# A change to a kernel

A Trainium2 kernel in raw Bass. Each change is traced through the code before it is run; then its result is given, and at the end why.

## The inputs

From the reference program:

~~~python
D_MODEL = 1024
BATCH = 1
SEQ = 512
DEPTH = 2
CHUNK = 64
Q_BLOCK = 128
D_MIX = D_MODEL
N_GROUPS = 4
GROUP_WIDTH = D_MIX // N_GROUPS
HEAD_DIM = 64
GROUP_HEADS = GROUP_WIDTH // HEAD_DIM
MLA_Q_LORA = D_MODEL // 4
MLA_KV_LORA = D_MODEL // 8
MLA_NOPE = HEAD_DIM
MLA_ROPE = HEAD_DIM // 2
MLA_V = HEAD_DIM
ROPE_BASE = 10000.0
DIFF_QK = HEAD_DIM // 2
IDX_HEADS = 8
IDX_DIM = 32
TOPK_MAX = 256
CONV_WIDTH = 3
NUM_BUCKETS = 32
MAX_DISTANCE = 128
N_BIAS_HEADS = 2 * GROUP_HEADS + GROUP_HEADS
NORM_EPS = 1e-6
NEG = -1e30
IN_COLS = sum(w for _, w in IN_SPLITS)
DEPTH_2 = 1
MIX_WIDTH = D_MODEL
N_HEADS = MIX_WIDTH // HEAD_DIM
N_HEADS_B = N_HEADS // 4
N_HEADS_A = N_HEADS - N_HEADS_B
WIDTH_A = N_HEADS_A * HEAD_DIM
WIDTH_B = N_HEADS_B * HEAD_DIM
DILATED_PATTERNS = ((128, 1), (512, 4), (2048, 16))
DIL_BLOCK = 128
MOBA_BLOCK = 256
MOBA_TOPK = 3
MOBA_QCHUNK = 64
N_MEM = 256
CROSS_HEADS = 4
CROSS_HEAD_DIM = D_MODEL // CROSS_HEADS
REL_BUCKETS = 32
def setup_inputs(seed=0):
    out = dict(first_inputs(seed))
    for name, value in second_inputs(seed + 1).items():
        if name != "x":
            out[name + "_2"] = value
    return out
def setup_inputs(seed=0):
    import zlib
    import numpy as np
    out = dict(_drawn_inputs(seed))
    spreads = {}
    factors = {'mla_qa_g': 8.0,
     'mla_kva_g': 7.48,
     'g_out_b_2': 3.321,
     'g_cross_2': 8.0,
     'g_mem_2': 8.0,
     'g_ffn2_2': 3.751}
    for name, (base, spread) in spreads.items():
        noise = np.random.default_rng([zlib.crc32(name.encode()), seed]).standard_normal(out[name].shape)
        drawn = base * np.exp(spread * noise) if base else spread * noise
        out[name] = __import__('jax').numpy.asarray(drawn.astype(out[name].dtype))
    for name, factor in factors.items():
        out[name] = (out[name] * factor).astype(out[name].dtype)
    return out
~~~

## The kernel

This version passes the check below. Parts that the changes do not touch are left out, as marked.

~~~python
from contextlib import ExitStack
import numpy as np
import concourse.bass as bass
from concourse import mybir
P = 128
S = 512
D = 1024
KC = D // P
NT = S // P
NQB = S // P
DEPTH = 2
CHUNK = 64
TOPK = S // 4
D_FF = 2816
FC = D_FF // P
# ... lines 16 to 37 left out
G_FFN1, G_MIX, G_OUT, G_CROSS, G_MEM, G_FFN2, G_FINAL, G_FIRST = range(0, 64, 8)
# ... lines 39 to 57 left out
FFN_JOBS = 2 * FC + KC
# ... lines 59 to 72 left out
FINAL_JOB = FFN2_JOB + FFN_JOBS
# ... lines 74 to 83 left out
R_NORM, R_LATENT, R_SUBLN, LAYER_ROOTS = 0, 1, 2, 3
R_FIRST, R_MIX, R_MEM, R_HEADS, R_CROSS, R_FFN2, R_FINAL = range(DEPTH * LAYER_ROOTS, DEPTH * LAYER_ROOTS + 7)
N_FIRST, N_MIX, N_CROSS, N_FFN2, N_FINAL = range(DEPTH, DEPTH + 5)
# ... lines 87 to 115 left out
def build(nc, x, wstream, params, gains, tab1, tab2, hot1, hot2, rope, ident_in, mem, lines1, lines2, out):
    ctx = ExitStack()
    with ctx:
# ... lines 119 to 123 left out
        def over(name, of, shape, word=0):
            return nc.alloc_sbuf_tensor_at(name, shape, F32, offset=place[of] + 4 * word)
        def sem(name):
            return ctx.enter_context(nc.semaphore(name))
        def bank(name):
            return ctx.enter_context(nc.psum_tensor(name, [P, S], F32))
        proj = [bank("proj0"), bank("proj1")]
        score = [bank("score0"), bank("score1")]
        turned = [bank("turned0"), bank("turned1")]
        opsum = [bank("o0"), bank("o1")]
# ... lines 134 to 136 left out
        xT = sb("xT", [P, KC, S])
        hhi = sb("hhi", [P, KC, S])
        hlo = sb("hlo", [P, KC, S])
        yT = sb("yT", [P, KC, S])
        ylo = over("ylo", "yT", [P, KC, S])
        R = sb("R", [P, S])
        ident = sb("ident", [P, P])
# ... lines 144 to 149 left out
        ms = sb("ms", [P, 16])
        prob = sb("prob", [P, 4, S])
# ... lines 152 to 156 left out
        pT = sb("pT", [P, 2, S])
        tanh = sb("tanh", [P, 2, S])
        tmp = sb("tmp", [P, 2, S])
# ... lines 160 to 171 left out
        bias1 = view(N_B1 + 1, S)
        qidxT, kidxT, widx = view(2, S), view(S), view(NT, 8)
        qA, kA, krope = view(4, S), view(4, S), view(2, S)
        ropes = view(2, S)
        cqn, ckvn = qidxT, kidxT
        bqT, bkT, cqT, ckT = view(2, S), view(2, S), view(2, S), view(2, S)
        vA, vBC = view(NT, 4 * HD), view(NT, 8 * HD)
        dBC = view(4, S)
        dB, dC = dBC[:, 0:2, :], dBC[:, 2:4, :]
        dU = tmp
        index = view(NQB - 1, S)
        relu = dBC
        cbias = view(4, S)
# ... lines 185 to 194 left out
        bias2 = view(N_B2 + 1, S)
        qT2, kT2, v2 = view(2, S), view(2, S), view(2, S)
# ... lines 197 to 200 left out
        o2sq = memnat[:, :, 0:S]
        ckT2, cv2, cqT2 = view(KC, MEM), view(2, D), view(KC, S)
        at[0] = at2
        onat = view(NT, D)
        assert ARENA - 2 * FC * S >= B2_EARLY * S
        inner_hi = over("inner_hi", "arena", [P, FC, S], ARENA - 2 * FC * S)
        inner_lo = over("inner_lo", "arena", [P, FC, S], ARENA - FC * S)
# ... lines 208 to 211 left out
        x_loaded, consts_loaded, par_loaded = sem("x_loaded"), sem("consts_loaded"), sem("par_loaded")
# ... lines 213 to 216 left out
        job_done = sem("job_done")
        job_free = [sem("job_free0"), sem("job_free1")]
        sq_ready, sq_added, sum_done = sem("sq_ready"), sem("sq_added"), sem("sum_done")
        mean_ready, root_ready = sem("mean_ready"), sem("root_ready")
# ... lines 221 to 238 left out
        turn_done, turn_out, pv_done = sem("turn_done"), sem("turn_out"), sem("pv_done")
        o_free = [sem("o_free0"), sem("o_free1")]
        oBsq_ready, y_done = sem("oBsq_ready"), sem("y_done")
        y_hi, y_ready = sem("y_hi"), sem("y_ready")
        ffn_step, inner_done, inner_split = sem("ffn_step"), sem("inner_done"), sem("inner_split")
        inner_ready = sem("inner_ready")
# ... lines 245 to 251 stand in the diff
        def sqg_of(c):
            return sqg[0 if c == 0 else 4 if c == KC - 1 else 1 + (c - 1) % 3]
        GATE_JOB = list(range(J_GAB, J_GAB + 4)) + list(range(J_GCD, J_GCD + 4))
        SPREAD_NO = {r: 2 * DEPTH + n for n, r in enumerate((R_FIRST, R_MIX, R_HEADS, R_CROSS, R_FFN2))}
        spread = [tmp[:, :, :].rearrange("p a b -> p (a b)").rearrange("p (a b) -> p a b", b=P),
# ... lines 257 to 263 left out
        def wait_out(eng, L, *jobs):
            for j in jobs:
                eng.wait_ge(job_free[bank_of(j)], uses(L, j) + 1)
        def wait_out2(eng, *jobs):
            for j in jobs:
                eng.wait_ge(job_free[j % 2], j // 2 + 1)
        def slot_used(eng, n):
            for at, j0, parts in ((FFN1_AT, FFN1_JOB, 0), (FFN2_AT, FFN2_JOB, 2 * KC)):
                if at <= n < at + 2 * FC:
                    eng.wait_ge(job_done, j0 + n - at + 1)
                    return
                m = n - at - 2 * FC
                if 0 <= m < 3 * KC:
                    if m % 3 < 2:
                        eng.wait_ge(part_done, parts + m // 3 * 2 + m % 3 + 1)
                    else:
                        eng.wait_ge(job_done, j0 + 2 * FC + m // 3 + 1)
                    return
            if n < KV_AT:
                what = (("Q", "K", "VT")[(n - PAIR_AT) % 3], (n - PAIR_AT) // 3)
            elif n < MIXOUT_AT:
                what = ("KV", n - KV_AT)
            else:
                what = (("OUT", "CQ", "CO")[(n - MIXOUT_AT) // KC], (n - MIXOUT_AT) % KC)
# ... lines 288 to 293 stand in the diff
            for n, (tab, hot, heads) in enumerate(((tab1, hot1, N_B1), (tab2, hot2, N_B2))):
                sp.dma_start(tabbuf[0:34, n, 0:heads], tab).then_inc(tab_loaded[n], 16)
                sp.dma_start(hotbuf[0:34, n, :], hot).then_inc(tab_loaded[n], 16)
            sp.wait_ge(x_loaded, 16 * NT)
            for s in range(RING):
                sp.dma_start(ring[:, s, :], wstream[s]).then_inc(wload[s], 16)
            for n, (heads, lines) in enumerate(((N_B1, lines1), (N_B2, lines2))):
                wait_out2(sp, BIAS_JOB + 2 * n, BIAS_JOB + 2 * n + 1)
                sp.dma_start(lines, linebuf[0:heads, n, :]).then_inc(line_saved, 16)
            sp.wait_ge(line_saved, 32)
            sp.wait_ge(job_done, PRE_JOBS)
            for h in range(N_B1):
                sp.dma_start(bias1[:, h, :], bass.AP(lines1.tensor, h * FW, [[1, P], [1, S]])).then_inc(bias1_loaded, 16)
            sp.dma_start(ropes[HD:HD + 32, :, :], rope).then_inc(bias1_loaded, 16)
            def load(n, s):
                src = wstream[n] if isinstance(n, int) else wstream[bass.ds(n, 1)].rearrange("a p n -> p (a n)")
                sp.dma_start(ring[:, s, :], src).then_inc(wload[s], 16)
            with sp.Fori(0, DEPTH) as L:
                for i in range(LAYER_SLOTS):
                    sp.wait_ge(job_done, layer_job(L, SLOT_JOB[i]) + 1)
                    load(L * LAYER_SLOTS + (i + RING), i % RING)
            def load2(first, last):
                for n in range(first, last):
                    if n + RING < N_SLOTS:
                        slot_used(sp, n)
                        load(n + RING, n % RING)
            def load_ffn(n0, j0):
                with sp.Fori(0, FC // 2) as i:
                    for s in range(4):
                        sp.wait_ge(job_done, i * 4 + (j0 + s + 1))
                        load(i * 4 + (n0 + s + RING), s)
                load2(n0 + 2 * FC, n0 + FFN_SLOTS)
            def load_bias2(heads):
                for h in heads:
                    sp.dma_start(bias2[:, h, :], bass.AP(lines2.tensor, h * FW, [[1, P], [1, S]])).then_inc(bias2_loaded, 16)
            load_bias2(range(B2_EARLY))
            load_ffn(FFN1_AT, FFN1_JOB)
            sp.wait_ge(job_done, FFN1_JOB + FFN_JOBS)
            load_bias2(range(B2_EARLY, N_B2))
# ... lines 333 to 338 stand in the diff
            pool.memset(halves[:, :], 0.0).then_inc(ones_set, 1)
            pool.memset(mhalf[:, :], -0.5).then_inc(ones_set, 1)
            pool.wait_ge(ones_set, 3)
            pool.memset(halves[0:HD, 0:1], 1.0).then_inc(ones_set, 1)
            pool.memset(halves[HD:P, 1:2], 1.0).then_inc(ones_set, 1)
            def root(n):
                pool.tensor_tensor(ms[:, 0:n], ms[:, 0:n], mhalf[:, 0:n], ALU.pow).then_inc(root_ready, 1)
# ... lines 346 to 367 left out
            def layer(L):
                pool.wait_ge(krope_moved, L + 1)
                pool.tensor_tensor(krope[HD:HD + 32, 0, :], krope[HD:HD + 32, 0, :], ropes[HD:HD + 32, 0, :], ALU.mult)\
                    .then_inc(krope_step, 1)
                pool.tensor_tensor(krope[HD:HD + 32, 1, :], krope[HD:HD + 32, 1, :], ropes[HD:HD + 32, 1, :], ALU.mult)\
# ... lines 373 to 393 left out
            with pool.Fori(0, DEPTH - 1) as L:
# ... lines 395 to 397 left out
            layer(DEPTH - 1)
# ... lines 399 to 430 left out
            add_squares(N_FINAL)
            norm_root(len(SPREAD_NO) + 2 * DEPTH)
        @block.tensor
        def _(pe):
            for n, heads in enumerate((N_B1, N_B2)):
                pe.wait_ge(tab_loaded[n], 32)
                for half in range(2):
                    j = BIAS_JOB + 2 * n + half
                    if j >= 2:
                        pe.wait_ge(job_free[j % 2], j // 2)
# ... lines 441 to 445 left out
            for c in range(KC):
                j = XT_JOB + c
                pe.wait_ge(job_free[j % 2], j // 2)
# ... lines 449 to 459 left out
            def norm_sum(n):
# ... lines 461 to 463 left out
                add_squares(turned[0], 0, sq_last).then_inc(sum_done, 1)
# ... lines 465 to 469 left out
            def norm_spread(r):
                pe.wait_ge(spread_ready, r + 1)
                spread_roots(turned[1], spread[0]).then_inc(spread_done, 1)
# ... lines 473 to 496 left out
            with pe.Fori(0, DEPTH) as L:
                def bank_free(j):
                    pe.wait_ge(job_free[bank_of(j)], uses(L, j))
# ... lines 500 to 556 left out
                spread_roots(turned[0], spread[0][:, NT:2 * NT, :]).then_inc(spread_done, 1)
# ... lines 558 to 583 left out
                def scores(a):
# ... lines 585 to 602 left out
                    pe.matmul(score[b][:, 0:W], lhsT, rhs, start=True, stop=True).then_inc(score_done, 1)
# ... lines 604 to 627 left out
                def fill(a):
                    if a in FILL:
                        in_job(FILL[a])
                    if a == SUB_SUM:
                        for pair in range(2):
# ... lines 633 to 635 left out
                            add_squares(proj[bank_of(j)], 0, oBsq[:, pair, :], True, weights=halves[:, :]).then_inc(job_done, 1)
# ... lines 637 to 652 left out
            def bank2(j):
                pe.wait_ge(job_free[j % 2], j // 2)
                return proj[j % 2]
# ... lines 656 to 659 left out
            def h_there(norm):
                def there(k):
                    if k == SUM_CHUNK:
                        norm_sum(norm)
                        if norm == N_FIRST:
# ... lines 665 to 667 left out
                            add_squares(turned[0], NT, sqg_of(KC - 1)).then_inc(sumg_done, 1)
                    pe.wait_ge(h_ready, H_OF[norm] * KC + k + 1)
                return there
            def ffn(j0, n0, norm, r):
                s0 = low_no(n0)
                def up_jobs(i, first=False):
                    for s in range(4):
                        j = j0 + s
                        pe.wait_ge(job_free[j % 2], i * 2 + j // 2)
                        pe.wait_ge(lo_ready, i * 4 + (s0 + s + 1))
                        products(proj[j % 2][:, :], s, s % 2, range(KC), hhi, hlo, chunk_of,
                                 there=h_there(norm) if first and s == 0 else None).then_inc(job_done, 1)
                        if first and s == 0:
                            norm_spread(r)
                            if r == R_FIRST:
                                spread_roots(turned[0], spread[0][:, NT:2 * NT, :]).then_inc(R1_ready, 1)
                up_jobs(0, True)
                with pe.Fori(1, FC // 2) as i:
                    up_jobs(i)
                j1, s1 = j0 + 2 * FC, s0 + 2 * FC
                with pe.Fori(0, 2) as i:
                    for c in range(4):
                        j = j1 + c
                        pe.wait_ge(job_free[j % 2], i * 2 + j // 2)
                        for u in range(3):
                            s = 3 * c + u
                            pe.wait_ge(lo_ready, i * 12 + (s1 + s + 1))
                            blocks = range(8 * u, min(8 * u + 8, FC))
                            if c == 0:
                                pe.wait_ge(inner_ready, (r != R_FIRST) * FC + blocks[-1] + 1)
                            products(proj[j % 2][:, :], s % RING, s % 2, blocks, inner_hi, inner_lo, chunk_of,
                                     first=(u == 0), last=(u == 2)).then_inc(job_done if u == 2 else part_done, 1)
# ... lines 700 to 726 left out
            def scores2(a):
# ... lines 728 to 732 left out
                pe.matmul(score[a % 2][:, 0:width(qb)], qT2[h * HD:(h + 1) * HD, pair % 2, qb * P:(qb + 1) * P],
                          kT2[h * HD:(h + 1) * HD, pair % 2, 0:width(qb)], start=True, stop=True).then_inc(score_done, 1)
            def turn2(g, kbs):
                pe.wait_ge(turn_out, GR2 + g - 1)
                pe.wait_ge(diag_ready, SM2 + g + 1)
                for kb in range(kbs):
                    mm = pe.matmul(turned[g % 2][:, kb * P:(kb + 1) * P], prob[:, g % 4, kb * P:(kb + 1) * P],
                                   diag[:, g % 4, :], start=True, stop=True)
                mm.then_inc(turn_done, 1)
            def pv2(g):
# ... lines 743 to 746 left out
                for kb in range(qb + 1):
                    at_v = kb * P + h * HD
                    mm = pe.matmul(opsum[pair % 2][h * HD:(h + 1) * HD, qb * P:(qb + 1) * P], v2[:, pair % 2, at_v:at_v + HD],
                                   pT[:, g % 2, kb * P:(kb + 1) * P], start=(kb == 0), stop=(kb == qb))
                mm.then_inc(pv_done, 1)
            def kv_job(n):
                j = MIX_JOB["KV", n]
                b = bank2(j)
# ... lines 755 to 778 left out
            add_squares(turned[0], 0, o2sq[:, 0, :], True)
            pe.wait_ge(o2sq_ready, KC - 1)
            add_squares(turned[0], NT, o2sq[:, 1, :])
            pe.wait_ge(o2sq_ready, KC)
            add_squares(turned[0], NT, sq[:, 0, :]).then_inc(o2sum_done, 1)
# ... lines 784 to 786 left out
            spread_roots(turned[1], spread[0][:, 0:NT, :])
            spread_roots(turned[0], spread[0][:, NT:2 * NT, :]).then_inc(spread_done, 1)
# ... lines 789 to 793 left out
            out_jobs("OUT", MIXOUT_AT, KC * DEPTH)
# ... lines 795 to 799 left out
            def scores3(a):
# ... lines 801 to 803 left out
                for i in range(2):
                    mm = pe.matmul(score[a % 2][:, 0:MEM], cqT2[:, 2 * h + i, qb * P:(qb + 1) * P], ckT2[:, 2 * h + i, :],
                                   start=(i == 0), stop=(i == 1))
                mm.then_inc(score_done, 1)
            def pv3(g):
                h, qb = g // 4, g % 4
                pe.wait_ge(turn_out, GR2 + 64 + g + 1)
                for i in range(2):
                    if qb == 0:
                        pe.wait_ge(o_free[i], (PR2 + 8) // 2 + h)
                    for kb in range(2):
                        mm = pe.matmul(opsum[i][:, qb * P:(qb + 1) * P], cv2[:, kb, (2 * h + i) * P:(2 * h + i + 1) * P],
                                       pT[:, g % 2, kb * P:(kb + 1) * P], start=(kb == 0), stop=(kb == 1))
                mm.then_inc(pv_done, 1)
            attend(range(16), [(a, [a]) for a in range(16)], scores3, lambda g: turn2(64 + g, 2), pv3, lambda a: None)
            out_jobs("CO", CO_AT, KC * (DEPTH + 1))
# ... lines 820 to 833 stand in the diff
                act.dma_start(xnat[:, t, :], x[t * P:(t + 1) * P, :]).then_inc(x_loaded, 16)
            act.dma_start(ident[:, :], ident_in).then_inc(consts_loaded, 16)
            act.dma_start(gain[:, :], gains).then_inc(consts_loaded, 16)
            act.dma_start(par[:, :], params[0]).then_inc(par_loaded, 16)
            for n, heads in enumerate((N_B1, N_B2)):
                for half in range(2):
                    j = BIAS_JOB + 2 * n + half
                    act.wait_ge(job_done, j + 1)
                    act.activation(linebuf[0:heads, n, half * (FW // 2):(half + 1) * (FW // 2)],
                                   proj[j % 2][0:heads, 0:FW // 2], ACT.Copy, scale=-1.0).then_inc(job_free[j % 2], 1)
            def square(n, c):
                if 3 <= c < KC - 1:
                    act.wait_ge(sq_added, n * (KC - 2) + max(1, c - 3))
                act.activation(sq[:, c % 3, :] if c < KC - 1 else sq_last, xT[:, c, :], ACT.Square).then_inc(sq_ready, 1)
            def high(src, dst, ready, scale=1.0):
                act.activation(rounded(dst), src, ACT.Copy, scale=scale).then_inc(ready, 1)
            def make_high(s, h, half=None):
                if half is None:
                    high(ring[:, s, :], whi[:, h, :], hi_ready)
                elif half == 0:
                    act.activation(rounded(whi[:, h, 0:SLOT // 2]), ring[:, s, 0:SLOT // 2], ACT.Copy)
                else:
                    high(ring[:, s, SLOT // 2:SLOT], whi[:, h, SLOT // 2:SLOT], hi_ready)
            def make_high2(n, half=None):
                if half != 1:
                    act.wait_ge(wload[n % RING], 16 * (n // RING + 1))
                    slot_used(act, n - 2)
                make_high(n % RING, n % 2, half)
            def high_h(gain_of, n, last_there, second):
                for c in range(KC):
# ... lines 864 to 868 left out
                    high(xT[:, c, :], hhi[:, c, :], hh_ready, gain_of(c))
            def copy_R(spreads):
                act.wait_ge(spread_done, spreads)
                act.activation(R[:, :], turned[1][:, :], ACT.Copy).then_inc(R_ready, 1)
            def softmax_exp(n, i, W):
                act.wait_ge(min_ready, n)
                act.activation(prob[:, i, 0:W], prob[:, i, 0:W], ACT.Exp, bias=negmax[:, i:i + 1], scale=-1.0,
                               accum_out=rowsum[:, i:i + 1]).then_inc(exp_ready, 1)
            def copy_turned(g, W, turns, pvs):
# ... lines 878 to 880 left out
                act.activation(pT[:, g, 0:W], turned[g][:, 0:W], ACT.Copy).then_inc(turn_out, 1)
# ... lines 882 to 886 left out
            with act.Fori(0, DEPTH) as L:
                def take(j):
                    act.wait_ge(job_done, layer_job(L, j) + 1)
                    return proj[bank_of(j)]
                def copy(j, dst, scale=1.0, cols=S):
                    src = take(j)
                    act.activation(dst, src[:, 0:cols], ACT.Copy, scale=scale).then_inc(job_free[bank_of(j)], 1)
                def prepare_after(j, half=None):
                    for i in PREP[j]:
                        if half != 1:
# ... lines 897 to 899 left out
                        make_high(i % RING, i % 2, half)
                act.wait_ge(par_loaded, L * 16 + 16)
# ... lines 902 to 911 left out
                act.activation(krope[HD:HD + 32, 1, :], krope[HD + 32:P, 1, :], ACT.Copy).then_inc(krope_moved, 1)
                prepare_after(J_KROPE)
                copy(J_WIDX, widx[:, :, :].rearrange("p t h -> p (t h)"), cols=8 * NT)
                for n in range(IDX_UNITS):
# ... lines 916 to 919 left out
                    act.activation(relu[:, n % 4, 0:width(qb)], score[n % 2][:, 0:width(qb)], ACT.Relu).then_inc(relu_ready, 1)
# ... lines 921 to 926 left out
                for j in range(J_VT[0], J_GAB):
                    if j in J_VT:
                        prepare_after(j)
                    else:
                        n = J_VN.index(j)
                        src = take(j)
                        act.activation(vBC[:, :, n * P:(n + 1) * P], src[:, :].rearrange("p (t c) -> p t c", c=P), ACT.Copy)\
                            .then_inc(job_free[bank_of(j)], 1)
                def gate(n):
# ... lines 936 to 938 left out
                    act.activation(tanh[:, n % 2, :], yT[:, n, :], ACT.Tanh, scale=0.5).then_inc(tanh_ready, 1)
# ... lines 940 to 945 left out
                for h in range(4):
                    src = take(J_UQ + h)
                    act.activation(qA[0:96, h, :], src[0:96, :], ACT.Copy, scale=-(96 ** -0.5))
                    act.activation(swq[HD:HD + 32, h, :], src[96:P, :], ACT.Copy, scale=-(96 ** -0.5)).then_inc(job_free[bank_of(J_UQ + h)], 1)
                for pair in range(2):
                    src = take(J_UK + pair)
                    act.activation(kA[0:HD, 2 * pair, :], src[0:HD, :], ACT.Copy)
                    act.activation(kA[0:HD, 2 * pair + 1, :], src[HD:P, :], ACT.Copy).then_inc(job_free[bank_of(J_UK + pair)], 1)
                for half in range(2):
                    src = take(J_UV + half)
                    act.activation(vA[:, 2 * half:2 * half + 2, :], src[:, :].rearrange("p (t c) -> p t c", c=256), ACT.Copy)\
                        .then_inc(job_free[bank_of(J_UV + half)], 1)
# ... lines 958 to 986 left out
                act.dma_start(par[:, :], params[bass.ds(L + 1, 1)].rearrange("a p n -> p (a n)")).then_inc(par_loaded, 16)
# ... lines 988 to 1009 left out
            def ffn(j0, n0, f, norm):
                def up_jobs(i):
                    for s in range(2):
                        j = j0 + 2 * s
                        prepare_up(i, 2 * s)
                        act.wait_ge(job_free[j % 2], i * 2 + (j // 2 + 1))
                        act.activation(tanh[:, s, :], tmp[:, s, :], ACT.Tanh, scale=0.5).then_inc(tanh_ready, 1)
                        prepare_up(i, 2 * s + 1)
                        act.wait_ge(inner_done, i * 2 + (f * FC + s + 1))
                        act.activation(rounded(inner_hi[:, bass.ds(i * 2 + s, 1), :].rearrange("p a n -> p (a n)")
                                               if not isinstance(i, int) else inner_hi[:, 2 * i + s, :]),
                                       tmp[:, s, :], ACT.Copy).then_inc(inner_split, 1)
                def prepare_up(i, s):
                    act.wait_ge(wload[(s + 2) % RING], i * 16 + 16 * ((n0 + s + 2) // RING + 1))
                    act.wait_ge(job_done, i * 4 + (j0 + s + 1))
                    make_high((s + 2) % RING, s % 2)
                up_jobs(0)
                with act.Fori(1, FC // 2) as i:
                    up_jobs(i)
                for t in range(3 * KC):
                    n = n0 + 2 * FC + t + 2
                    if n < min(n0 + FFN_SLOTS + 1, N_SLOTS):
                        make_high2(n)
                    if t % 3 == 2:
                        c = t // 3
                        if c < KC - 1:
                            wait_out2(act, j0 + 2 * FC + c)
                            square(norm, c)
            ffn(FFN1_JOB, FFN1_AT, 0, N_MIX)
# ... lines 1039 to 1041 left out
            def kv_copy(n):
                j = MIX_JOB["KV", n]
                act.wait_ge(job_done, j + 1)
                if n < KC:
                    dst, src = ckT2[:, n, :], proj[j % 2][:, 0:MEM]
                else:
                    dst = cv2[:, :, (n - KC) * P:(n - KC + 1) * P]
                    src = proj[j % 2][:, 0:MEM].rearrange("p (t c) -> p t c", c=P)
                act.activation(dst, src, ACT.Copy).then_inc(job_free[j % 2], 1)
            def after_mix(what, n, half=None):
                j = MIX_JOB[what, n]
                if what in ("Q", "K", "VT"):
                    if slot_after(what, n) < KV_AT:
                        make_high2(slot_after(what, n), half)
                    return
                if half == 1:
# ... lines 1058 to 1060 left out
                if what == "MT":
                    act.wait_ge(job_done, j + 1)
                    act.activation(memT[:, n, :], proj[j % 2][:, 0:MEM], ACT.Copy).then_inc(job_free[j % 2], 1)
                    wait_out2(act, j)
                    act.activation(memsq[:, n, :], memT[:, n, :], ACT.Square).then_inc(memsq_ready, 1)
                if what == "VN":
# ... lines 1067 to 1069 left out
                    act.activation(v2[:, n % 2, :], proj[j % 2][:, :], ACT.Copy).then_inc(job_free[j % 2], 1)
            for what in MIX_ORDER[:4 + KC]:
                after_mix(*what)
            def square_heads(c, to):
                act.wait_ge(o_free[c % 2], (PR2 + c) // 2 + 1)
                act.activation(to, yT[:, c, :], ACT.Square).then_inc(o2sq_ready, 1)
            for a in range(64 + LOOK + 2):
# ... lines 1077 to 1081 left out
                for half in range(2):
                    if a - 1 - half in MIX_FILL:
                        after_mix(*MIX_FILL[a - 1 - half], half)
# ... lines 1085 to 1090 left out
            def high_y2(c):
                high(yT[:, c, :], hhi[:, c, :], y_hi)
# ... lines 1093 to 1124 left out
                        high_y2(2 * h + i)
            out_jobs("CO", CO_AT, N_FFN2)
            high_h(lambda c: gain[:, G_FFN2 + c:G_FFN2 + c + 1], N_FFN2, lambda: wait_out2(act, MIX_JOB["CO", KC - 1]),
                   lambda: make_high2(FFN2_AT + 1))
            copy_R(SPREAD_NO[R_FFN2] + 1)
            ffn(FFN2_JOB, FFN2_AT, 1, N_FINAL)
# ... lines 1131 to 1146 stand in the diff
                dve.wait_ge(hi_ready, count)
                dve.tensor_tensor(rounded(wlo[:, s, :]), ring[:, s, :], whi[:, h, :], ALU.subtract).then_inc(lo_ready, 1)
            def make_low2(n):
                make_low(n % RING, n % 2, split_no(n) + 1)
            def low_h(h8, c, gain_ap):
                dve.wait_ge(hh_ready, h8 + (c + 1))
                dve.scalar_tensor_tensor(rounded(hlo[:, c, :]), xT[:, c, :], gain_ap, hhi[:, c, :], ALU.mult, ALU.subtract)\
                    .then_inc(h_ready, 1)
            def low_y(count, c):
                dve.wait_ge(y_hi, count)
                dve.tensor_tensor(rounded(ylo[:, c, :]), yT[:, c, :], hhi[:, c, :], ALU.subtract).then_inc(y_ready, 1)
            def mean_squares(src, parts):
                for to, src_at, n, size in parts:
                    ins = dve.tensor_scalar(ms[:, to:to + n], src[:, src_at:src_at + n], 1.0 / size, EPS, ALU.mult, ALU.add)
                return ins
            def spread_diag(r, to, columns):
                dve.wait_ge(root_ready, r + 1)
                for i, c in enumerate(columns):
                    ins = dve.tensor_scalar(to[:, i, :], ident[:, :], ms[:, c:c + 1], None, ALU.mult)
                return ins
            def norm(n, h8, r, gain_of, second):
                for c in range(SUM_CHUNK + 1):
                    low_h(h8, c, gain_of(c))
                dve.wait_ge(sum_done, n + 1)
                mean_squares(turned[0], ((0, 0, NT, D),)).then_inc(mean_ready, 1)
                for c in range(SUM_CHUNK + 1, KC):
                    low_h(h8, c, gain_of(c))
# ... lines 1174 to 1185 left out
            def row_diag(n, i, extra=None):
                dve.wait_ge(rrow_ready, n)
                if extra is None:
                    dve.tensor_scalar(diag[:, i, :], ident[:, :], rrow[:, i:i + 1], None, ALU.mult).then_inc(diag_ready, 1)
                else:
                    dve.tensor_scalar(diag[:, i, :], ident[:, :], rrow[:, i:i + 1], extra, ALU.mult, ALU.mult)\
                        .then_inc(diag_ready, 1)
            def residual(j_done, j, c, scale):
                dve.wait_ge(job_done, j_done)
                dve.scalar_tensor_tensor(xT[:, c, :], proj[j % 2][:, :], scale, xT[:, c, :], ALU.mult, ALU.add)\
                    .then_inc(job_free[j % 2], 1)
            def scaled(dst, src, factors, scale=1.0):
                if scale == 1.0:
                    return dve.tensor_tensor(dst, src, factors, ALU.mult)
                return dve.scalar_tensor_tensor(dst, src, scale, factors, ALU.mult, ALU.mult)
            for c in range(KC):
                j = XT_JOB + c
                dve.wait_ge(job_done, j + 1)
                dve.tensor_copy(xT[:, c, :], proj[j % 2][:, :]).then_inc(job_free[j % 2], 1)
            dve.wait_ge(consts_loaded, 16 * 2)
            dve.tensor_tensor(gain2[:, :], gain[:, G_FIRST:G_FIRST + KC], gain[:, G_FFN1:G_FFN1 + KC], ALU.mult)\
                .then_inc(gain2_ready, 1)
            make_low(0, 0, 1)
            with dve.Fori(0, DEPTH) as L:
# ... lines 1210 to 1214 left out
                def take(j):
                    dve.wait_ge(job_done, layer_job(L, j) + 1)
                    return proj[bank_of(j)]
                def out_of(j, dst, scale=1.0):
                    scaled(dst, take(j)[:, :], R[:, :], scale).then_inc(job_free[bank_of(j)], 1)
                dve.wait_ge(par_loaded, L * 16 + 16)
                norm(L, L * KC, L * LAYER_ROOTS + R_NORM, lambda c: par[:, P_NORM + c:P_NORM + c + 1],
                     lambda: make_low(1, 1, L * LAYER_SPLIT + 2))
                for i in range(2):
                    a = P_LAM + 64 * i
                    dve.tensor_tensor_reduce(lamtmp[:, 32 * i:32 * i + 32],
                                             par[:, a:a + 32], par[:, a + 32:a + 64], 1.0, 0.0,
                                             ALU.mult, ALU.add, lam[:, i:i + 1]).then_inc(lam_step, 1)
# ... lines 1228 to 1234 left out
                scaled(krope[HD + 32:P, 1, :], src[HD + 32:P, :], R[HD + 32:P, :]).then_inc(job_free[bank_of(J_KROPE)], 1)
                prepare_after(J_KROPE)
                wait_out(dve, L, J_WIDX)
                for n in range(IDX_UNITS):
# ... lines 1239 to 1242 left out
                    if h == 0:
                        dve.tensor_scalar(index[:, qb - 1, 0:W], relu[:, n % 4, 0:W], w, None, ALU.mult).then_inc(idx_added, 1)
                    else:
                        dve.wait_ge(idx_added, L * IDX_UNITS + (n - 2))
                        dve.scalar_tensor_tensor(index[:, qb - 1, 0:W], relu[:, n % 4, 0:W], w, index[:, qb - 1, 0:W],
                                                 ALU.mult, ALU.add).then_inc(idx_added, 1)
# ... lines 1249 to 1278 left out
                mean_squares(turned[0], ((0, 0, NT, 256), (NT, NT, NT, 128))).then_inc(mean_ready, 1)
# ... lines 1280 to 1302 left out
                for qb in range(1, NQB):
                    dve.wait_ge(topk_step, L * steps + (steps - 3 + qb))
                    dve.tensor_scalar(index[:, qb - 1, 0:width(qb)], index[:, qb - 1, 0:width(qb)], TAKEN / 2, NEG,
                                      ALU.is_gt, ALU.mult).then_inc(mask_ready, 1)
                dve.wait_ge(lam_exp, L + 1)
                dve.tensor_tensor(lam[:, 4:5], lam[:, 3:4], lam[:, 2:3], ALU.subtract).then_inc(lam_ready, 1)
                dve.tensor_tensor(lam[:, 6:7], par[:, P_SUBLN:P_SUBLN + 1], par[:, P_LCOMP:P_LCOMP + 1], ALU.mult).then_inc(lam_ready, 1)
# ... lines 1310 to 1313 left out
                for h in range(4):
                    wait_out(dve, L, J_UQ + h)
                    dve.tensor_tensor(qA[r, h, :], qA[r, h, :], ropes[r, 0, :], ALU.mult).then_inc(rope_step, 1)
                    dve.tensor_tensor(swq[r, h, :], swq[r, h, :], ropes[r, 1, :], ALU.mult).then_inc(rope_step, 1)
# ... lines 1318 to 1330 left out
                def o_out(pair6):
                    branch, pair = pair6 // 2, pair6 % 2
                    dve.wait_ge(pv_done, L * LAYER_GR + 8 * (pair6 + 1))
                    if branch == 1:
                        dve.tensor_copy(oB[:, pair, :], opsum[pair6 % 2][:, :]).then_inc(o_free[pair6 % 2], 1)
                    else:
                        c = 2 * branch + pair
                        dve.wait_ge(gate_ready, L * 8 + (c + 1))
                        dve.tensor_tensor(yT[:, c, :], opsum[pair6 % 2][:, :], yT[:, c, :], ALU.mult)\
                            .then_inc(o_free[pair6 % 2], 1)
                def conv(j, part):
# ... lines 1342 to 1344 left out
                    if part == 0:
                        out_of(j, dU[:, i, :])
                        wait_out(dve, L, j)
                        dve.tensor_tensor(dU[:, i, :], dU[:, i, :], dC[:, i, :], ALU.mult).then_inc(conv_step, 1)
                    if part == 1:
                        dve.wait_ge(conv_step, s0 + 1)
                        dve.tensor_scalar(dC[:, i, :], dU[:, i, :], w[2], None, ALU.mult).then_inc(conv_step, 1)
                    if part in (1, 2):
                        late = part
                        dve.wait_ge(conv_step, s0 + (1 + late))
                        dve.scalar_tensor_tensor(dC[:, i, late:S], dU[:, i, 0:S - late], w[2 - late], dC[:, i, late:S],
                                                 ALU.mult, ALU.add).then_inc(conv_step, 1)
                    if part == 3:
                        dve.wait_ge(conv_step, s0 + 4)
                        dve.tensor_tensor(dC[:, i, :], dC[:, i, :], dB[:, i, :], ALU.mult).then_inc(conv_step, 1)
                        dve.wait_ge(gate_ready, L * 8 + (6 + i + 1))
                        dve.wait_ge(conv_step, s0 + 5)
                        dve.tensor_tensor(yT[:, 6 + i, :], dC[:, i, :], yT[:, 6 + i, :], ALU.mult).then_inc(y_done, 1)
# ... lines 1363 to 1366 left out
                for a in range(LAST_STEP):
# ... lines 1368 to 1373 left out
                    if a < LAYER_SM:
                        row_min(a % 4, width(UNITS[a][2]), score[a % 2], bias_of(a))
# ... lines 1376 to 1389 left out
                    if a == SUB_MEAN:
                        for pair in range(2):
                            ins = mean_squares(take(J_SUBLN + pair), ((8 * pair, 0, 2 * NT, HD),))
                            ins.then_inc(job_free[bank_of(J_SUBLN + pair)], 1)
# ... lines 1394 to 1398 left out
                    if a == SUB_OUT:
                        for pair in range(2):
                            j = J_SUBLN + 2 + pair
                            dve.scalar_tensor_tensor(oB[:, pair, :], oB[:, pair, :], lam[:, 6:7], take(j)[:, :],
                                                     ALU.mult, ALU.mult).then_inc(job_free[bank_of(j)], 1)
                            wait_out(dve, L, j)
                            dve.wait_ge(gate_ready, L * 8 + (2 + pair + 1))
                            dve.tensor_tensor(yT[:, 2 + pair, :], oB[:, pair, :], yT[:, 2 + pair, :], ALU.mult).then_inc(y_done, 1)
                    for n, c in enumerate(Y_ORDER):
                        if Y_STEP[c] + 1 == a:
                            low_y(L * KC + (n + 1), c)
                for c in range(KC):
                    residual(layer_job(L, J_OUT + c) + 1, PRE_JOBS + J_OUT + c, c, 0.5)
                    if c < KC - 1:
# ... lines 1413 to 1419 stand in the diff
                        j = j0 + 2 * s
                        c = i * 2 + s
                        dve.wait_ge(job_done, i * 4 + (j + 1))
                        scaled(tmp[:, s, :], proj[j % 2][:, :], R[:, :]).then_inc(job_free[j % 2], 1)
                        if not (first and s == 0):
                            low_inner(c - 1, 1 - s)
                        make_low((2 * s + 2) % RING, 0, i * 4 + (s0 + 2 * s + 3))
                        if first and f == 0:
                            norm_first(4 * s)
                            norm_first(4 * s + 1)
                        dve.wait_ge(tanh_ready, c + (DEPTH * 8 + f * FC + 1))
                        dve.scalar_tensor_tensor(tmp[:, s, :], tanh[:, s, :], 1.0, tmp[:, s, :], ALU.add, ALU.mult)\
                            .then_inc(ffn_step, 1)
                        dve.wait_ge(job_done, i * 4 + (j + 2))
                        dve.wait_ge(ffn_step, c + (f * FC + 1))
                        dve.tensor_tensor(tmp[:, s, :], tmp[:, s, :], proj[(j + 1) % 2][:, :], ALU.mult)\
                            .then_inc(job_free[(j + 1) % 2], 1)
                        dve.wait_ge(job_free[(j + 1) % 2], i * 2 + ((j + 1) // 2 + 1))
                        dve.tensor_tensor(tmp[:, s, :], tmp[:, s, :], R[:, :], ALU.mult).then_inc(inner_done, 1)
                        make_low((2 * s + 3) % RING, 1, i * 4 + (s0 + 2 * s + 4))
                        if first and f == 0:
                            norm_first(4 * s + 2)
                            norm_first(4 * s + 3)
                def low_inner(c, s):
                    dve.wait_ge(inner_split, c + (f * FC + 1))
                    at = (lambda t: t[:, c, :]) if isinstance(c, int) else \
                        (lambda t: t[:, bass.ds(c, 1), :].rearrange("p a n -> p (a n)"))
                    dve.tensor_tensor(rounded(at(inner_lo)), tmp[:, s, :], at(inner_hi), ALU.subtract).then_inc(inner_ready, 1)
                up_jobs(0, True)
                with dve.Fori(1, FC // 2) as i:
                    up_jobs(i)
                low_inner(FC - 1, 1)
                for t in range(3 * KC):
                    n = n0 + 2 * FC + t + 2
                    if n < min(n0 + FFN_SLOTS + 1, N_SLOTS):
                        make_low2(n)
# ... lines 1456 to 1461 stand in the diff
            mean_squares(turned[0], ((0, 0, NT, D),))
            dve.tensor_scalar(ms[:, NT:2 * NT], turned[0][:, NT:2 * NT], 1.0 / D, None, ALU.mult).then_inc(meang_step, 1)
            dve.wait_ge(meang_step, 1)
            dve.scalar_tensor_tensor(ms[:, NT:2 * NT], ms[:, 0:NT], EPS, ms[:, NT:2 * NT], ALU.mult, ALU.add)\
                .then_inc(mean_ready, 1)
            for c in range(SUM_CHUNK + 1, KC):
# ... lines 1468 to 1470 left out
            dve.wait_ge(R_ready, DEPTH + 1)
            def norm_first(c):
                dve.wait_ge(R1_ready, 1)
                dve.scalar_tensor_tensor(xT[:, c, :], xT[:, c, :], gain_of(G_FIRST)(c), turned[0][:, :], ALU.mult, ALU.mult)
            ffn(FFN1_JOB, FFN1_AT, 0, N_MIX)
            norm(N_MIX, H_OF[N_MIX] * KC, R_MIX, gain_of(G_MIX), lambda: make_low2(PAIR_AT + 1))
            dve.wait_ge(R_ready, DEPTH + 2)
            def after_mix(what, n):
                j = MIX_JOB[what, n]
                if what in ("Q", "K", "VT"):
                    dve.wait_ge(job_done, j + 1)
                    scaled({"Q": qT2, "K": kT2, "VT": vT2}[what][:, n % 2, :], proj[j % 2][:, :], R[:, :],
                           -(HD ** -0.5) if what == "Q" else 1.0).then_inc(job_free[j % 2], 1)
# ... lines 1484 to 1486 left out
                if what == "MSUM":
                    dve.wait_ge(job_done, j + 1)
                    mean_squares(proj[j % 2], ((0, 0, MEM // P, D),)).then_inc(job_free[j % 2], 1)
                if what == "MROOT":
                    dve.wait_ge(job_done, j + 1)
                    for c in range(KC):
                        dve.scalar_tensor_tensor(memN[:, c, :], memT[:, c, :], gain_of(G_MEM)(c), proj[j % 2][:, 0:MEM],
                                                 ALU.mult, ALU.mult)\
                            .then_inc(*((memN_ready, 1) if c < KC - 1 else (job_free[j % 2], 1)))
            def o_out2(pair):
                dve.wait_ge(pv_done, GR2 + 8 * (pair + 1))
                dve.tensor_copy(yT[:, pair, :], opsum[pair % 2][:, :]).then_inc(o_free[pair % 2], 1)
# ... lines 1499 to 1502 left out
            for a in range(64 + LOOK + 3):
                if a < 64:
                    pair, qb, h = unit2(a)
                    scores_there(SM2 + a + 1, GR2 + a - 3 if a >= 4 else None)
                    row_min(a % 4, width(qb), score[a % 2], rising(bias2[:, 2 * pair + h, :], width(qb)))
# ... lines 1508 to 1518 left out
            mean_squares(turned[0], ((0, 0, NT, 768), (NT, NT, NT, 256))).then_inc(mean_ready, 1)
            spread_diag(R_HEADS, spread[0], range(2 * NT)).then_inc(spread_ready, 1)
            dve.wait_ge(spread_done, SPREAD_NO[R_HEADS] + 1)
            for c in range(KC):
                dve.scalar_tensor_tensor(yT[:, c, :], yT[:, c, :], gain_of(G_OUT)(c), turned[1 - c // 6][:, :],
                                         ALU.mult, ALU.mult).then_inc(heads_ready, 1)
                if c >= 2:
                    low_y(KC * DEPTH + c - 1, c - 2)
                if c == 4:
                    make_low2(MIXOUT_AT)
            for c in range(KC - 2, KC):
                low_y(KC * DEPTH + c + 1, c)
# ... lines 1531 to 1537 left out
            norm(N_CROSS, H_OF[N_CROSS] * KC, R_CROSS, gain_of(G_CROSS), lambda: make_low2(CQ_AT + 1))
            dve.wait_ge(R_ready, DEPTH + 3)
            for c in range(KC):
                j = MIX_JOB["CQ", c]
                dve.wait_ge(job_done, j + 1)
                scaled(cqT2[:, c, :], proj[j % 2][:, :], R[:, :], -1.0 / 16).then_inc(job_free[j % 2], 1)
                make_low2(CQ_AT + c + 2)
            def o_out3(h):
                dve.wait_ge(pv_done, GR2 + 64 + 4 * (h + 1))
                for i in range(2):
                    dve.tensor_copy(yT[:, 2 * h + i, :], opsum[i][:, :]).then_inc(o_free[i], 1)
            for a in range(16 + LOOK + 4):
                if a < 16:
                    scores_there(SM2 + 64 + a + 1, GR2 + 64 + a - 3)
                    row_min(a % 4, MEM, score[a % 2], bias2[:, N_B2, 0:MEM])
# ... lines 1553 to 1556 left out
                if a >= LOOK + 5 and (a - LOOK - 5) % 4 == 0:
                    o_out3((a - LOOK - 5) // 4)
                if a >= LOOK + 6 and (a - LOOK - 6) % 4 == 0:
                    for c in range((a - LOOK - 6) // 2, (a - LOOK - 6) // 2 + 2):
                        low_y(KC * (DEPTH + 1) + c + 1, c)
            out_jobs("CO", CO_AT)
# ... lines 1563 to 1573 stand in the diff
def _pad(w, words):
    return np.concatenate([w, np.zeros(w.shape[:-1] + (words - w.shape[-1],), np.float32)], axis=-1)
def _ffn_slots(gu, down):
    both = _blocks(gu).reshape(2, FC, P, SLOT).transpose(1, 0, 2, 3).reshape(2 * FC, P, SLOT)
    d = _pad(_blocks(down), 3 * SLOT).reshape(KC, P, 3, SLOT).transpose(0, 2, 1, 3).reshape(3 * KC, P, SLOT)
    return [both, d]
# ... lines 1580 to 1617 left out
def kernel(**inputs):
# ... lines 1619 to 1622 left out
    for l in range(DEPTH):
# ... lines 1624 to 1634 left out
    params = np.zeros((DEPTH + 1, P, N_PAR), np.float32)
    for l in range(DEPTH):
# ... lines 1637 to 1657 left out
    ang = (np.arange(S, dtype=np.float32)[None, :] * freq[:, None]).astype(np.float32)
# ... lines 1659 to 1666 left out
    aps.append(nc.dram_tensor("out", (S, D), F32, kind="ExternalOutput").ap())
# ... lines 1668 to 1670 left out
~~~

## The check

Each version is built for the chip and then run in the instruction-level simulator with its race detector on. The run must end, and the outputs must be finite and agree with the reference within bounds. A version can fail by a data race, a semaphore race, a deadlock, NaN or inf, wrong values, a read of memory that it has not written, or a refusal by the build. The simulator fills memory that was never written with NaN and refuses most reads of bytes that still belong to an earlier tile.

## Change 1, to the kernel above

~~~diff
--- before.py
+++ after.py
@@ -245,7 +245,8 @@
         o2sq_ready, o2sq_added, o2sum_done = sem("o2sq_ready"), sem("o2sq_added"), sem("o2sum_done")
         heads_ready = sem("heads_ready")
         memsq_ready, memN_ready = sem("memsq_ready"), sem("memN_ready")
-        xg_ready, out_saved = sem("xg_ready"), sem("out_saved")
+        xg_ready, final_turned, out_saved = sem("xg_ready"), sem("final_turned"), sem("out_saved")
+        onat_ready = [sem("onat_ready0"), sem("onat_ready1")]
         UNITS, GROUPS = layer_units(), layer_groups()
         ENDS = {g[0]: n for n, g in enumerate(GROUPS)}
         cbias_users = [a for a, u in enumerate(UNITS) if u[0] == "C" and u[2]]
@@ -288,6 +289,8 @@
             eng.wait_ge(job_done, MIX_JOB[what] + 1)
         def slot_after(what, n):
             return PAIR_AT + 3 * n + ("Q", "K", "VT").index(what) + 2
+        final_bank = [proj[FINAL_JOB % 2], proj[1 - FINAL_JOB % 2], score[0], score[1], opsum[0], opsum[1], turned[1],
+                      proj[FINAL_JOB % 2]]
         block = ctx.enter_context(nc.Block())
         @block.sync
         def _(sp):
@@ -333,6 +336,12 @@
             sp.dma_start(memnat, mem.rearrange("(t p) d -> p t d", p=P)).then_inc(mem_loaded, 16)
             load2(PAIR_AT, FFN2_AT)
             load_ffn(FFN2_AT, FFN2_JOB)
+            for n in range(8):
+                t, half = n // 2, n % 2
+                sp.wait_ge(onat_ready[half], t + 1)
+                sp.dma_start(out[t * P:(t + 1) * P, half * S:(half + 1) * S], onat[:, t, half * S:(half + 1) * S])\
+                    .then_inc(out_saved, 16)
+            sp.wait_ge(out_saved, 16 * 8)
         @block.gpsimd
         def _(pool):
             pool.memset(ones[:, :], 1.0).then_inc(ones_set, 1)
@@ -820,14 +829,17 @@
             ffn(FFN2_JOB, FFN2_AT, N_FFN2, R_FFN2)
             for n in range(8):
                 t, half = n // 2, n % 2
-                if n == 2:
+                if n < 2:
+                    bank2(FINAL_JOB + n)
+                if n == 1:
                     norm_sum(N_FINAL)
-                b = bank2(FINAL_JOB + n)
+                if n == 7:
+                    pe.wait_ge(onat_ready[0], 1)
                 for c in range(4):
                     if t == 0:
                         pe.wait_ge(xg_ready, 4 * half + c + 1)
-                    mm = pe.transpose(b[:, c * P:(c + 1) * P], yT[:, 4 * half + c, t * P:(t + 1) * P], ident[:, :])
-                mm.then_inc(job_done, 1)
+                    mm = pe.transpose(final_bank[n][:, c * P:(c + 1) * P], yT[:, 4 * half + c, t * P:(t + 1) * P], ident[:, :])
+                mm.then_inc(final_turned, 1)
         @block.scalar
         def _(act):
             for t in range(NT):
@@ -1131,16 +1143,10 @@
             wait_out2(act, FINAL_JOB - 1)
             square(N_FINAL, KC - 1)
             act.wait_ge(root_ready, R_FINAL + 1)
-            for n in range(8):
-                j = FINAL_JOB + n
-                t, half = n // 2, n % 2
-                act.wait_ge(job_done, j + 1)
-                act.activation(onat[:, t, half * S:(half + 1) * S], proj[j % 2][:, :], ACT.Copy, scale=ms[:, t:t + 1])\
-                    .then_inc(job_free[j % 2], 1)
-                if half:
-                    wait_out2(act, j - 1, j)
-                    act.dma_start(out[t * P:(t + 1) * P, :], onat[:, t, :]).then_inc(out_saved, 16)
-            act.wait_ge(out_saved, 16 * NT)
+            for t in range(NT):
+                act.wait_ge(final_turned, 2 * t + 1)
+                act.activation(onat[:, t, 0:S], final_bank[2 * t][:, :], ACT.Copy, scale=ms[:, t:t + 1]).then_inc(onat_ready[0], 1)
+            act.wait_ge(par_loaded, 16 * (DEPTH + 1))
         @block.vector
         def _(dve):
             def make_low(s, h, count):
@@ -1413,7 +1419,7 @@
                         prepare_after(J_OUT + c)
             def gain_of(g0):
                 return lambda c: gain[:, g0 + c:g0 + c + 1]
-            def ffn(j0, n0, f, norm8):
+            def ffn(j0, n0, f, next_norm):
                 s0 = split_no(n0)
                 def up_jobs(i, first=False):
                     for s in range(2):
@@ -1456,6 +1462,9 @@
                     if t % 3 == 2:
                         c = t // 3
                         residual(j0 + 2 * FC + c + 1, j0 + 2 * FC + c, c, 0.25)
+                        if next_norm == N_FINAL:
+                            wait_out2(dve, j0 + 2 * FC + c)
+                            dve.tensor_scalar(yT[:, c, :], xT[:, c, :], gain_of(G_FINAL)(c), None, ALU.mult).then_inc(xg_ready, 1)
             for c in range(SUM_CHUNK + 1):
                 low_h(H_OF[N_FIRST] * KC, c, gain2[:, c:c + 1])
             dve.wait_ge(sumg_done, 1)
@@ -1563,11 +1572,13 @@
             norm(N_FFN2, H_OF[N_FFN2] * KC, R_FFN2, gain_of(G_FFN2), lambda: make_low2(FFN2_AT + 1))
             dve.wait_ge(R_ready, DEPTH + 4)
             ffn(FFN2_JOB, FFN2_AT, 1, N_FINAL)
-            for c in range(KC):
-                wait_out2(dve, FINAL_JOB - KC + c)
-                dve.tensor_scalar(yT[:, c, :], xT[:, c, :], gain_of(G_FINAL)(c), None, ALU.mult).then_inc(xg_ready, 1)
             dve.wait_ge(sum_done, N_FINAL + 1)
             mean_squares(turned[0], ((0, 0, NT, D),)).then_inc(mean_ready, 1)
+            dve.wait_ge(root_ready, R_FINAL + 1)
+            for t in range(NT):
+                dve.wait_ge(final_turned, 2 * t + 2)
+                dve.tensor_scalar(onat[:, t, S:2 * S], final_bank[2 * t + 1][:, :], ms[:, t:t + 1], None, ALU.mult)\
+                    .then_inc(onat_ready[1], 1)
 def _blocks(w):
     k, n = w.shape
     return w.reshape(k // P, P, n // P, P).transpose(2, 1, 0, 3).reshape(n // P, P, -1)
~~~

### Trace

1. The hunks, in order.
 - Semaphores `final_turned` and `onat_ready[0..1]` are added.
 - `final_bank` lists proj[F%2], proj[1-F%2], score0, score1, o0, o1, turned1, proj[F%2], where F = FINAL_JOB.
 - SP gets eight half-row stores of `onat` to `out`, then a wait on `out_saved` for 128.
 - PE keeps `bank2` only for n=0 and 1, moves `norm_sum(N_FINAL)` from n=2 to n=1, waits `onat_ready[0]` >= 1 at n=7, and increments `final_turned` instead of `job_done`.
 - ACT evacuates even n only. Its stores and `out_saved` wait go, and a `par_loaded` wait of 48 comes.
 - DVE `ffn` renames `norm8` to `next_norm`. The scaled copy into `yT` moves next to each FFN2 residual.
 - DVE evacuates odd n into `onat[:, t, S:2S]`.

2. Names. `norm8` became `next_norm`. The printed body of the DVE `ffn` uses f, j0, n0 and s0, and nowhere `norm8`. Calls pass N_MIX (3) and N_FINAL (6), so the new branch runs only for FFN2. `gain_of` is defined ahead of `ffn`. `final_bank` is built before the Block, after proj, score, opsum and turned exist. Every name resolves.

3. The early write of `yT`. `residual` writes xT[:, c, :] and increments `job_free[j % 2]`; then `wait_out2(dve, j0 + 2 * FC + c)` waits for j//2+1. With j even, jobs 0,2,..,j give j/2+1 increments, the last being this residual. Job j+2, where it still increments `job_free`, is evacuated by DVE later in its own order, so no other increment can meet the wait. The same-engine read after write is therefore covered by a semaphore, for c=0, c=3 and c=7 alike.

4. Does anyone still read `yT` or `ylo` (same bytes) during the FFN2 down jobs? PE's down products read `inner_hi` and `inner_lo`, which lie over the arena, and the ring. The last readers of `ylo` are the CO jobs. DVE has taken their `job_done` in out_jobs before the FFN2 norm, and PE completes matmuls in order. ACT read yT in `high_y2`, and DVE's `low_y` waited on `y_hi` for it. The allocation lines for `sq`, `sq_last` and the second spread buffer are left out. `spread[0]` is over `tmp`, and the FFN path prints no yT use. This closes on the printed lines.

5. PE, n=0. `bank2(F)` waits `job_free[F%2]` >= F//2, which is all earlier jobs of that bank. The four transposes wait `xg_ready` 1 to 4, then `final_turned`=1. For n=1, `bank2(F+1)` likewise needs (F+1)//2, supplied by jobs below F for either parity of F. The final jobs' own `job_done` and `job_free` increments are gone. Printed later waits on them stop at F: SP's load waits and ACT's `wait_out2(act, FINAL_JOB - 1)` lie below it.

6. `norm_sum` at n=1. It needs the squares, which ACT makes after residuals and Pool adds. None of those depends on PE's final transposes. It writes turned[0], which is in no `final_bank` slot. Its previous reader was DVE's mean for N_FFN2, ahead of the root that led to the FFN2 spread. So `sum_done` rises after n=0, and n=1 follows with `xg_ready` 5 to 8, which DVE has issued without waiting for PE again.

7. Banks newly written with no direct wait. Could score0 or score1 still be read? Their last readers are the `row_min` calls of the third attention. Those feed min_ready, the exp, the diag and `turn2`'s `diag_ready` wait on PE. PE passed that before CO. opsum: `o_out3` copies with `o_free`, `low_y` follows through `y_hi`, and CO consumes the result. The omitted out_jobs lines hold the exact wait, but CO could not get its low part without it. turned[1]: the last reader is ACT's `copy_R`, which increments `R_ready`. DVE waits `R_ready` DEPTH+4 before the FFN2 jobs, and their `job_free` increments are what PE waits for. All three chains reach PE.

8. n=7 reuses proj[F%2], whose first content belongs to n=0. ACT's t=0 copy reads it and increments `onat_ready[0]`, an engine-attached completion. PE waits for >= 1, and only that reader exists. Bank n=1 (the other proj) is read by DVE and never rewritten. So no two engines meet in one bank: PE is in bank n, ACT is in even slots already turned, DVE in odd ones, and `mean_squares` in turned[0].

9. Counts. `final_turned` runs 1 to 8, four transposes at a time in PE order. ACT waits 1,3,5,7 for slots 0,2,4,6. DVE waits 2,4,6,8 for slots 1,3,5,7. Slot 7 at t=3 is `final_bank[7]`, waiting 8. The indexing matches.

10. A cycle? PE n=7 needs ACT t=0, which needs `root_ready` 13 (R_FINAL=12) and `final_turned` 1. The root needs DVE's mean, then `sum_done`, issued by PE before n=1. DVE reaches the mean before its own evacuation waits. Had `norm_sum` stood after n=7 this would lock; it stands at n=1. No cycle.

11. `ms` on DVE. It is rewritten by Pool's pow. DVE's new `wait_ge(root_ready, R_FINAL + 1)` precedes the reads, and nobody writes ms afterwards. The scalar is a [P,1] SBUF operand, input 0 is PSUM fp32 and output SBUF fp32: one PSUM tensor input, legal. ACT's form is unchanged.

12. `onat` bytes. It is an arena view, and inner tiles or attention tiles may share its bytes. DVE writes only after `final_turned` 2, which PE signals after its last down product, so its reads of those tiles are done. ACT wrote some of those tiles too, but PE's consumption lies in between. ACT writes columns 0:512, DVE 512:1024: disjoint.

13. SP. Store n waits `onat_ready[n%2]` >= n//2+1; each semaphore has a single incrementing engine. At n=0: onat_ready[0]>=1, rows 0:128, columns 0:512. At n=5: onat_ready[1]>=3, rows 256:384, columns 512:1024. At n=7: 4. The regions of `out` are disjoint. Only the sum 128 is waited for, so mixing completions cannot deceive it. SP reaches this after `load_ffn(FFN2_AT, FFN2_JOB)`, whose waits end before F.

14. Waits removed with ACT's block: `wait_out2(act, j-1, j)` guarded a store now issued by SP behind `onat_ready`. The `par_loaded` wait needs 16 from the first load plus 16 per layer for DEPTH=2, total 48, which is exactly 16*(DEPTH+1). It is satisfiable.

15. Values: each n transposes yT chunk 4*half+c of token block t, scaled by ms[:, t]. Output columns half*512 + c*128 match as before. Three extra semaphores are a small growth, though the total cannot be formed.

16. Weighing: no fault was found. The riskiest access is PE's transposes into score, opsum and turned1 without a direct wait. It is closed by the `diag_ready` wait, the `y_hi`/`low_y` chain and `dve.wait_ge(R_ready, DEPTH + 4)`. Next is the reuse of proj at n=7, closed by `pe.wait_ge(onat_ready[0], 1)`. The forecast is that the version should pass, with leftover doubt in the unprinted allocation lines.

Verdict before the run: it passes the check (chance of passing: 88 in 100).

### Result

The version passed the check.

## Why change 1 passed

A near version failed with a semaphore race:

~~~text
SemaphoreRace: The program ends on core 0 but no engine of the core is ordered after these semaphore increments. Wait for each on core 0 before the program ends (a plain Pool drain also waits for Pool's own DMAs):
  semaphore $110 par_loaded: Activation (I-8374) (incremented it to 48)
~~~

From that version to this one:

~~~diff
--- before.py
+++ after.py
@@ -1147,4 +1147,5 @@
                 act.wait_ge(final_turned, 2 * t + 1)
                 act.activation(onat[:, t, 0:S], final_bank[2 * t][:, :], ACT.Copy, scale=ms[:, t:t + 1]).then_inc(onat_ready[0], 1)
+            act.wait_ge(par_loaded, 16 * (DEPTH + 1))
         @block.vector
         def _(dve):
~~~

The closest break is the end of ACT's stream. In each of the two layers ACT issues `act.dma_start(par[:, :], params[bass.ds(L + 1, 1)]...).then_inc(par_loaded, 16)`, so the last trip loads a third parameter row that no layer uses. The printed waits inside the layers, `L * 16 + 16`, reach only 32. They put no engine after the increment to 48.

The near version lacked only `act.wait_ge(par_loaded, 16 * (DEPTH + 1))`. The checker reported that the program ends with no engine ordered after `par_loaded`, "incremented it to 48". The added wait asks for 16 * 3 = 48, which the initial load and two layer loads supply. The deciding rule comes from the message: before the program ends, some engine of the core must be ordered after every DMA's semaphore increment.

The kernel before the change had no such wait. Its ACT engine issued the final stores after that load and ended on `act.wait_ge(out_saved, 16 * NT)`. That version passed, so the checker likely had ACT ordered after the increment to 48 through that wait. Ring order alone puts a later write after an earlier read, not after an earlier write, and how the checker counted this completion is not shown. With the stores on SP this cover was gone. The Trainium skill's page on DMA says that completion is not FIFO per issuing engine, though a semaphore increment lands after earlier writes of its own SDMA engine.

The reused banks are held by `pe.wait_ge(onat_ready[0], 1)` and the earlier chains through DVE. Removing those was not run.

On a chip. No chip run of this version is shown, and a pass in the simulator leaves that open.

The trace in hindsight. The forecast was right. Recounting gives the same values: root 13 for R_FINAL = 12, 128 for `out_saved`, and 48 for `par_loaded`. Steps 7, 8, 10 and 14 carried the pass. Step 14 showed that the new wait can be met, but did not say what fails without it: the removed `act.wait_ge(out_saved, 16 * NT)` had likely been the last cover for the unused third load. Step 16 therefore named the bank reuse as riskiest and left this out. Steps 4 and 7 leaned partly on left-out lines (buffer placement and out_jobs). The pass settles those doubts for the simulator only.

To carry over. When output stores move from one engine's DMA queue to another's, check whether the old final wait also covered earlier DMAs on that queue, and that for each DMA's increment, even of a load nobody uses, some engine is still ordered after it before the program ends.
